# A change to a kernel

A Trainium2 kernel in Tile. Each change is traced through the code before it is run; then its result is given, and at the end why.

## The inputs

From the reference program:

~~~python
D_MODEL = 1024
BATCH = 1
SEQ = 256
DEPTH = 2
A_PAIRS = ((128, 1), (512, 4), (2048, 16))
A_GROUPS = len(A_PAIRS)
A_HEADS = 4
A_HEAD_DIM = 128
A_GROUP_WIDTH = A_HEADS * A_HEAD_DIM
A_QKV_WIDTH = A_GROUPS * A_GROUP_WIDTH
A_OUT = A_GROUP_WIDTH
A_BLOCK = 128
ROPE_THETA = 500000.0
ROT_DIM = A_HEAD_DIM // 4
B_HEAD_DIM = 128
B_HEADS = D_MODEL // B_HEAD_DIM
B_WIDTH = B_HEADS * B_HEAD_DIM
CONV_K = 4
CHUNK = 64
IN_WIDTHS = (A_QKV_WIDTH, A_QKV_WIDTH, A_QKV_WIDTH,
             3 * B_WIDTH,
             B_WIDTH,
             B_HEADS,
             B_HEADS,
             D_MODEL, D_MODEL)
N_IN = int(sum(IN_WIDTHS))
IN_SPLITS = [int(s) for s in np.cumsum(IN_WIDTHS)[:-1]]
D_FF = 2816
N_EXPERTS = 8
TOP_K = 2
D_EXPERT = 3584
N_DENSE = (DEPTH + 1) // 2
N_MOE = DEPTH // 2
DN_ALPHA = (2 * DEPTH) ** 0.25
DN_BETA = (8 * DEPTH) ** -0.25
LN_EPS = 1e-5
RMS_EPS = 1e-6
kernel_name = "hybrid_dilated_attn_gated_deltanet_moe_deepnorm"
~~~

The reference program's inputs, by name, type and shape:

~~~text
x: float32 [1, 256, 1024]
positions: int32 [1, 256]
w_in: float32 [2, 1024, 10768]
conv_w: float32 [2, 4, 3072]
a_log: float32 [2, 8]
dt_bias: float32 [2, 8]
dn_norm_w: float32 [2, 128]
w_branch_a: float32 [2, 512, 1024]
w_branch_b: float32 [2, 1024, 1024]
w_out: float32 [2, 1024, 1024]
ln1_g: float32 [2, 1024]
ln1_b: float32 [2, 1024]
ffn_w_gate: float32 [1, 1024, 2816]
ffn_w_up: float32 [1, 1024, 2816]
ffn_w_down: float32 [1, 2816, 1024]
router_w: float32 [1, 1024, 8]
moe_w_gate: float32 [1, 8, 1024, 3584]
moe_w_up: float32 [1, 8, 1024, 3584]
moe_w_down: float32 [1, 8, 3584, 1024]
ln2_g: float32 [2, 1024]
ln2_b: float32 [2, 1024]
~~~

## The kernel

This version passes the check below. Parts that the changes do not touch are left out, as marked.

~~~python
import math
from contextlib import ExitStack
import numpy as np
import concourse.bass as bass
import concourse.tile as tile
from concourse import mybir
F32 = mybir.dt.float32
F32R = mybir.dt.float32r
BF16 = mybir.dt.bfloat16
I32 = mybir.dt.int32
U32 = mybir.dt.uint32
AF = mybir.ActivationFunctionType
OP = mybir.AluOpType
AX = mybir.AxisListType
PSUM = bass.MemoryType.PSUM
P = 128
D = 1024
S = 256
DEPTH = 2
ALPHA = (2 * DEPTH) ** 0.25
LN_EPS = 1e-5
RMS_EPS = 1e-6
D_FF = 2816
NE = 8
D_EXP = 3584
RANKS = (0, 1, 5, 2, 6, 3, 7, 4)
NARROW = (1, 2, 3, 4)
NEG = -1.0e30
C_QB, C_Z, C_BA, C_GA, C_GB = 4608, 7680, 8704, 8720, 9744
INV_FREQ = (500000.0 ** (-np.arange(0, 32, 2, dtype=np.float64) / 32)).astype(np.float32)
def f32(ap):
    return ap.bitcast(F32)
def hlf(tiles):
    def f(k, t):
        x = tiles[k // 2][:, k % 2]
        return x[:, t * P:(t + 1) * P], x[:, S + t * P:S + (t + 1) * P]
    return f
def trunk_blocks():
    for l in range(DEPTH):
        def sq(key, c0, n=512):
            for kg in range(2):
                yield key + (kg,), "w_in", l, 4 * kg, 4, c0, n
# ... lines 43 to 68 left out
def moe_pieces(nm, c, j):
    first = 12 * c + {"mg": 0, "mu": 4, "md": 8}[nm] + 2 * j
    return first, first + 1
def lay_out(inputs):
    def piece(w, r0, c0, n):
        return w[..., r0 * P:(r0 + 2) * P, c0:c0 + n].reshape(w.shape[:-2] + (2, P, n)).swapaxes(-3, -2).reshape(
            w.shape[:-2] + (P, 2 * n))
# ... lines 76 to 87 left out
class Stream:
    def __init__(self, k, raw, spl):
        self.k, self.raw_cap, self.spl_cap = k, raw, spl
        self.subs = []
        self.key = {}
        self.raw = {}
        self.split = {}
        self.n_dma = 0
        self.n_split = 0
        self.retired = 0
        self.done_subs = set()
        self.share = False
    def caps(self, raw, spl):
        self.raw_cap, self.spl_cap = raw, spl
    def add(self, key, srcs, n, plain=False):
        first = len(self.subs)
        self.subs += [(src, n, plain) for src in srcs]
        self.key[key] = list(range(first, len(self.subs)))
    def dma_to(self, i):
        while self.n_dma <= min(i, len(self.subs) - 1):
            src, n, _ = self.subs[self.n_dma]
            if callable(src):
                src = src()
            t = self.k.k4([P, 2, 512], name="raw")
            self.k.nc.sync.dma_start(t[:, :, :n], src[:, :2 * n].rearrange("p (k n) -> p k n", k=2))
            self.raw[self.n_dma] = t
            self.n_dma += 1
# ... lines 115 to 140 left out
    def use(self, s):
        self.advance(s)
        return self.split[s]
    def retire(self, s):
        self.done_subs.add(s)
        del self.split[s]
        while self.retired in self.done_subs:
            self.done_subs.discard(self.retired)
            self.retired += 1
class Kern:
    def __init__(self, tc, A, out):
        self.tc, self.nc, self.A, self.out = tc, tc.nc, A, out
        self.chains = []
        self.fronts = []
        self.flags = set()
        self.unit = 0
    def add_chain(self, gen, name, gap=2, front=False):
        c = [gen, name, -100, gap]
        if front:
            self.fronts.append(c)
        else:
            self.chains.append(c)
    def step_chain(self, c):
        try:
            r = next(c[0])
        except StopIteration:
            (self.fronts if c in self.fronts else self.chains).remove(c)
            self.flags.add(c[1])
            return True
        if r is not None:
            return False
        c[2] = self.unit
        return True
# ... lines 174 to 186 left out
    def finish(self, names):
        guard = 0
        while not all(n in self.flags for n in names):
            self.unit += 1
            for c in list(self.fronts) + list(self.chains):
                self.step_chain(c)
            guard += 1
            assert guard < 10000, (names, [c[1] for c in self.chains])
    def run(self, gen, n=3):
        for _ in gen:
            self.tick(n)
    def traced(self):
        return self.nc.cur_bb.bb.instructions
    def as_written(self, first):
        last = {}
        for n, ins in enumerate(self.traced()):
            if ins.engine not in (mybir.EngineType.PE, mybir.EngineType.DVE, mybir.EngineType.Activation):
                continue
            if n >= first and ins.engine in last:
                self.tc.add_manual_dep(ins, last[ins.engine].name, mybir.DependencyInfo(
                    mybir.DependencyClass.NoSync, mybir.DependencyReason.DATA), reason="as written")
            last[ins.engine] = ins
    def k4(self, shape, dt=F32, name="k4"):
        return self.sp.tile(shape, dt, name=name, tag="k4", bufs=self.n4)
    def k2(self, shape, dt=F32, name="k2"):
        return self.sp.tile(shape, dt, name=name, tag="k2", bufs=self.n2)
    def xa(self, shape, name):
        return self.mp.tile(shape, F32, name=name, tag="xa", bufs=2)
    def acc(self, name="acc"):
        return self.pp.tile([P, 512], F32, name=name, tag="acc", bufs=4)
    def bg(self, name="bg"):
        return self.pp.tile([P, 512], F32, name=name, tag="bg", bufs=4)
    def small(self, shape, name, bufs=1, dt=F32):
        return self.mp.tile(shape, dt, name=name, tag=name, bufs=bufs)
    def transpose_hl(self, src_blocks, dst, k0, t):
        nc = self.nc
        n = len(src_blocks)
        ps = self.bg("tp")
        for j, b in enumerate(src_blocks):
            nc.tensor.transpose(ps[:, j * P:(j + 1) * P], b, self.ident)
        for j in range(0, n, 2):
            v = ps[:, j * P:(j + 2) * P].rearrange("p (k c) -> p k c", c=P)
            d = dst[(k0 + j) // 2]
            hi = d[:, :, t * P:(t + 1) * P]
            self.last_act = nc.scalar.copy(hi, v)
            self.last_dve = nc.vector.tensor_tensor(d[:, :, S + t * P:S + (t + 1) * P], v, f32(hi), op=OP.subtract)
    def hl(self, kb, name):
        return [self.k4([P, 2, 512], F32R, name=name) for _ in range(kb // 2)]
    def constants(self):
        nc, A = self.nc, self.A
        cp = self.cp
        jp = cp.tile([P, P], I32, name="jp")
        nc.gpsimd.iota(jp, pattern=[[1, P]], base=0, channel_multiplier=-1)
        self.ident = cp.tile([P, P], F32, name="ident")
        nc.vector.tensor_scalar(self.ident, jp[:, :P], 0.0, None, op0=OP.is_equal)
        self.ones = cp.tile([P, P], F32, name="ones")
        nc.vector.memset(self.ones, 1.0)
        self.jp = jp
    def constants2(self):
# ... lines 246 to 248 left out
        self.triU = cp.tile([P, P], F32, name="triU")
        nc.vector.tensor_scalar(self.triU, jp[:, :P], 0.0, None, op0=OP.is_ge)
        self.triS = cp.tile([P, P], BF16, name="triS")
        nc.vector.tensor_scalar(self.triS, jp[:, :P], 0.0, None, op0=OP.is_gt)
        self.ones16 = cp.tile([P, P], BF16, name="ones16")
        nc.vector.memset(self.ones16, 1.0)
        self.mbD = cp.tile([P, P], F32, name="mbD")
        nc.vector.tensor_scalar(self.mbD, jp[:, :P], 0.0, NEG, op0=OP.is_lt, op1=OP.mult)
        self.mhalf = cp.tile([P, 16], F32, name="mhalf")
        nc.vector.memset(self.mhalf, -0.5)
    def masks(self):
# ... lines 260 to 266 left out
        for g, dil in enumerate((1, 4, 16)):
            m = cp.tile([P, S], BF16, name=f"am{g}")
# ... lines 269 to 288 left out
        self.lmask = cp.tile([P, P], BF16, name="lm")
# ... lines 290 to 295 left out
    def rope_tables(self):
        nc, A = self.nc, self.A
# ... lines 298 to 321 left out
        self.cos2 = self.cp.tile([P, 2, 2, 16], F32, name="cos2")
        self.sin2 = self.cp.tile([P, 2, 2, 16], F32, name="sin2")
# ... lines 324 to 327 left out
    def behind(self, *ins):
        es = ExitStack()
        for i in ins:
            es.enter_context(self.tc.issue_after(i.ins))
        return es
    def x_parts(self, t):
        for h in range(2):
            with self.behind(*([self.last_act, self.last_dve] if h or t else [])):
                self.transpose_hl([self.x[t][:, (h * 4 + k) * P:(h * 4 + k + 1) * P] for k in range(4)], self.xhl, h * 4, t)
    def x_late(self):
        for _ in range(2):
            yield
        with self.behind(self.last_pe):
            self.x_parts(1)
    def start_up(self):
        with self.behind(self.last_act, self.last_dve):
            self.prep_layer_small(self.L)
        yield
        with self.behind(self.last_act, self.last_dve):
            self.rope_tables()
        for _ in self.masks():
            yield
    def plan(self):
        W, A = self.W, self.A
        first = 0
        for key, _, _, _, kb, _, n in trunk_blocks():
# ... lines 354 to 356 left out
        def piece(r, j):
            if r == 0:
                return A["moe"][0, j]
            def src():
                if r not in self.reg:
                    self.reg[r] = self.nc.values_load(self.eidi[0:1, r:r + 1], engines=(mybir.EngineType.SP,), min_val=0,
                                                      max_val=NE - 1)
                return A["moe"][bass.ds(self.reg[r], 1), j].rearrange("o p n -> (o p) n")
            return src
        def add(nm, r, c, j):
            W.add((nm, r, c, j), [piece(r, i) for i in moe_pieces(nm, c, j)], 512, nm == "md" and self.plain(r))
# ... lines 368 to 378 left out
    def plain(self, r):
        return r not in NARROW
    def gemm(self, keys, accs, x, first=True, last=True, tiles=(0, 1)):
        nc, W = self.nc, self.W
# ... lines 383 to 398 left out
        nc, W = self.nc, self.W
# ... lines 400 to 416 left out
    def hold(self, groups, accs, x, done, first=True):
        for r in self.gemm_hold(groups, accs, x, first):
            if r is None:
                self.tick()
            else:
                done(r)
    def load_layer_small(self, l, q):
        nc, A = self.nc, self.A
        L = {}
# ... lines 426 to 430 left out
        def bc(v, n):
            return bass.AP(tensor=v.tensor, offset=v.offset, ap=[[0, P], [1, n]])
# ... lines 433 to 438 left out
    def prep_layer_small(self, L):
        nc = self.nc
        L["w16p"] = self.narrow_parts(L["w16"], 16)
        ps = self.bg("cwT")
        nc.tensor.transpose(ps[:, :96], L["cw"], self.ident[:96, :96])
        L["cwT"] = self.small([P, 96], "cwT", 1)
        nc.scalar.copy(L["cwT"], ps[:, :96])
        nc.scalar.activation(L["al"][:, 0], L["al"][:, 0], AF.Exp)
# ... lines 447 to 463 left out
    def narrow_parts(self, w, n):
        nc = self.nc
        p = self.small([P, 8, 2 * n], f"wn{n}", 1, F32R)
        nc.scalar.copy(p[:, :, :n], w)
        nc.vector.tensor_tensor(p[:, :, n:], w, f32(p)[:, :, :n], op=OP.subtract)
        return p
    def beta_decay(self, L):
# ... lines 471 to 505 left out
        G = self.small([P, 2, 8], "G", 1)
# ... lines 507 to 511 left out
        nc.scalar.activation(ex, G, AF.Exp, scale=1.0)
# ... lines 513 to 515 left out
        nc, W = self.nc, self.W
# ... lines 517 to 543 left out
    def conv(self, L, half, part, b, cv):
# ... lines 545 to 547 left out
        y = self.mp.tile([P, S], F32, name="cy", tag="cy", bufs=3)
        th = self.mp.tile([P, S], F32, name="cth", tag="cth", bufs=3)
# ... lines 550 to 552 left out
        nc.scalar.activation(th, y, AF.Tanh, scale=0.5)
# ... lines 554 to 561 left out
    def wait(self, *names):
        while not all(n in self.flags for n in names):
            yield "wait"
    def stats(self, l, L, half):
        nc = self.nc
        yield from self.wait(*[("conv", l, half, p, b) for p in range(2) for b in range(4)], ("bd", l))
        H = [P, 4, P]
# ... lines 569 to 584 left out
        rs = self.small([P, 2, 2, 4], "rs", 2)
# ... lines 586 to 590 left out
        sc = self.small([P, 5, 2, 4], f"sc{half}", 1)
# ... lines 592 to 598 left out
    def pin(self, f, *a, **kw):
        return self.tc.keep_in_program_order(f(*a, **kw))
# ... lines 601 to 604 left out
        def blocks(t, h):
            return bass.AP(tensor=t.tensor, offset=t.offset + h * P, ap=[[n * 4 * P + n, P // n], [4 * P, n], [1, n]])
# ... lines 607 to 609 left out
        A, X, tmp = w[:64, 0], w[:64, 1], tmp[:64]
# ... lines 611 to 617 left out
        for _ in range(self.Y0):
# ... lines 619 to 629 left out
        for _ in range(self.Y1):
# ... lines 631 to 639 left out
        for _ in range(self.Y2):
            yield
    def delta(self, l, L, half, c):
# ... lines 643 to 647 left out
        sc, rs = L["sc", half], L["rs", half]
        H = [P, 4, P]
# ... lines 650 to 669 left out
        LT = self.k2(H, name="LT")
        AT = self.k2(H, name="AT")
# ... lines 672 to 688 left out
        E = self.k2(H, name="E")
# ... lines 690 to 817 left out
    def rope(self, x, L, l, g, part):
# ... lines 819 to 821 left out
        for t in range(2):
            xr = x[:, t].rearrange("p (h d) -> p h d", h=4)[:, :, :32].rearrange("p h (j i) -> p h j i", j=2)
            a = self.mp.tile(A4, F32, name="ra", tag="ra", bufs=2)
            b = self.mp.tile(A4, F32, name="rb", tag="rb", bufs=2)
# ... lines 826 to 840 left out
    def attention(self, l, L, g):
# ... lines 842 to 847 left out
        O = self.k4([P, 2, 512], name="O")
        pr = []
        for t in range(2):
            K = P * (t + 1)
# ... lines 852 to 892 left out
    def combine(self, l, L):
        nc = self.nc
        M = self.small([P, 2, 4], "cM", 1)
# ... lines 896 to 910 left out
        H = [P, 4, P]
# ... lines 912 to 924 left out
    def nat(self, keys, x):
        a = [self.acc("n0"), self.acc("n1")]
        yield from self.gemm(keys, a, x)
        return a
# ... lines 929 to 942 left out
    def gate_gemm(self, l, nm, f, L):
        nc = self.nc
        a = yield from self.nat([((nm, l, f, kg), 4 * kg) for kg in range(2)], hlf(self.xhl))
        for t in range(2):
            if f == 0:
                L[nm, t] = self.k4([P, D], name=nm)
            nc.scalar.activation(L[nm, t][:, f * 512:(f + 1) * 512], a[t], AF.Tanh, scale=0.5)
        yield
# ... lines 951 to 967 left out
    def merge_t(self, L, f, t):
        yield "later"
        if t == 0:
            self.mT += self.hl(4, "mT")
        self.transpose_hl([L["ga", t][:, (f * 4 + k) * P:(f * 4 + k + 1) * P] for k in range(4)], self.mT, f * 4, t)
    def norm_stats(self, t, eps):
        nc = self.nc
        x = self.x[t]
        st = self.small([P, 2, 6], "bnst", 2)
        for h in range(2):
            nc.vector.bn_stats(st[:, h], x[:, h * 512:(h + 1) * 512])
        mv = self.small([P, 4], "bnmv", 2)
        nc.vector.bn_aggr(mv[:, 0:2], st)
        nc.vector.tensor_scalar(mv[:, 2:3], mv[:, 1:2], eps, None, op0=OP.add)
        nc.gpsimd.tensor_tensor(mv[:, 3:4], mv[:, 2:3], self.mhalf[:, 0:1], op=OP.pow)
        return mv
    def layer_norm(self, t, eps, g, b, dst):
        nc = self.nc
        x = self.x[t]
        mv = self.norm_stats(t, eps)
        for h in range(2):
            s = slice(h * 512, (h + 1) * 512)
            nc.vector.scalar_tensor_tensor(x[:, s], x[:, s], mv[:, 0:1], g[:, s], op0=OP.subtract, op1=OP.mult)
            nc.vector.scalar_tensor_tensor(x[:, s], x[:, s], mv[:, 3:4], b[:, s], op0=OP.mult, op1=OP.add)
            self.transpose_hl([x[:, (h * 4 + k) * P:(h * 4 + k + 1) * P] for k in range(4)], dst, h * 4, t)
    def ln_params(self, which, l, q):
        out = []
        for s in "gb":
            t = self.k4([P, D], name="ln" + s)
            v = self.A[f"ln{which}_{s}"][l]
            q.dma_start(t, bass.AP(tensor=v.tensor, offset=v.offset, ap=[[0, P], [1, D]]))
            out.append(t)
        return out
    def layer(self, l):
        nc = self.nc
        L = self.L
# ... lines 1004 to 1011 left out
        if l == 0:
            self.add_chain(self.start_up(), ("start",), 3)
        self.W.caps(*self.CAP_MID)
        self.add_chain(self.beta_decay(L), ("bd", l), 2)
        for half in range(2):
# ... lines 1017 to 1025 left out
        for g in range(3):
            for part in range(1 if g == 0 else 0, 3):
                self.run(self.at_gemm(l, g, part, L))
            if g == 0:
                for f in range(2):
                    self.run(self.z_gemm(l, f, L))
        for nm in ("ga", "gb"):
            for f in range(2):
                self.run(self.gate_gemm(l, nm, f, L))
# ... lines 1035 to 1037 left out
        for f in range(2):
            self.run(self.branch(l, f, L))
        g1, b1 = self.ln_params(1, l, nc.gpsimd)
        self.x = self.load_x(l)
        self.W.caps(*(self.CAP_WO1 if l else self.CAP_WO))
        wa = {t: [self.acc("wo"), self.acc("wo")] for t in range(2)}
        self.finish([("mrg", l, f, t) for f in range(2) for t in range(2)])
        def done(t):
            if l and t == 0:
                self.W.caps(*self.CAP_MOE0)
            for f in range(2):
                xs = self.x[t][:, f * 512:(f + 1) * 512]
                nc.vector.scalar_tensor_tensor(xs, xs, 2.0 * ALPHA, wa[t][f], op0=OP.mult, op1=OP.add)
            self.layer_norm(t, 4 * LN_EPS, g1, b1, self.xhl)
        self.W.share = bool(l)
        self.hold([[(("wo", l, f, kg), 4 * kg) for kg in range(2)] for f in range(2)], wa, hlf(self.mT), done)
    def ffn(self):
# ... lines 1055 to 1058 left out
        for c in range(6):
# ... lines 1060 to 1065 left out
            def up(t, au):
                nc.vector.tensor_tensor(gs[t][:, :n], gs[t][:, :n], au[:, :n], op=OP.mult)
                self.add_chain(self.ffn_t(gs[t], ht, t), ("ffn", c, t), 1, front=True)
            if c == 0:
                a = {t: [self.acc("fg"), self.acc("fu")] for t in range(2)}
                def done(t):
                    nc.scalar.activation(gs[t][:, :n], a[t][0][:, :n], AF.Silu)
                    up(t, a[t][1])
                self.hold(kg_, a, xk, done)
                self.W.caps(*self.CAP_FFN)
            else:
                ag = [self.acc("fg0"), self.acc("fg1")]
                self.run(self.gemm(kg_[0], ag, xk))
                for t in range(2):
                    nc.scalar.activation(gs[t][:, :n], ag[t][:, :n], AF.Silu)
                au = [self.acc("fu0"), self.acc("fu1")]
                self.run(self.gemm(kg_[1], au, xk))
                for t in range(2):
                    up(t, au[t])
        acc = {t: [self.acc("fd"), self.acc("fd")] for t in range(2)}
        g2, b2 = self.ln_params(2, 0, nc.gpsimd)
        hk = hlf(hT)
        for kg in range(4):
            self.finish([("ffn", kg, t) for t in range(2)])
            for f in range(2):
                self.run(self.gemm([(("fd", kg, f), 4 * kg)], {t: acc[t][f] for t in range(2)}, hk, first=(kg == 0),
                                   last=False))
        self.finish([("ffn", kg, t) for kg in (4, 5) for t in range(2)])
        self.W.caps(*self.CAP_FD)
        def done(t):
            for f in range(2):
                xs = self.x[t][:, f * 512:(f + 1) * 512]
                nc.vector.scalar_tensor_tensor(xs, xs, ALPHA, acc[t][f], op0=OP.mult, op1=OP.add)
            self.layer_norm(t, LN_EPS, g2, b2, self.xhl)
            nc.gpsimd.dma_start(self.xd[t * P:(t + 1) * P, :], self.x[t])
        self.hold([[(("fd", kg, f), 4 * kg) for kg in (4, 5)] for f in range(2)], acc, hk, done, first=False)
    def ffn_t(self, g, ht, t):
        nc = self.nc
        yield "later"
        n = 2 * len(ht)
        ps = self.bg("tp")
        for j in range(n):
            nc.tensor.transpose(ps[:, j * P:(j + 1) * P], g[:, j * P:(j + 1) * P], self.ident)
        for j in range(len(ht)):
            v = ps[:, j * S:(j + 1) * S].rearrange("p (k c) -> p k c", c=P)
            hi = ht[j][:, :, t * P:(t + 1) * P]
            nc.scalar.copy(hi, v)
            nc.vector.tensor_tensor(ht[j][:, :, S + t * P:S + (t + 1) * P], v, f32(hi), op=OP.subtract)
    def route(self):
        nc = self.nc
# ... lines 1116 to 1120 left out
        self.ioP = cp.tile([P, P], F32, name="ioP")
        nc.gpsimd.iota(self.ioP, pattern=[[1, P]], base=0, channel_multiplier=0, allow_small_or_imprecise_dtypes=True)
        self.ioL = cp.tile([P, 2, 64], F32, name="ioL")
# ... lines 1124 to 1133 left out
        for t in range(2):
# ... lines 1135 to 1143 left out
            nc.scalar.copy(hi, self.x[t])
            nc.vector.tensor_tensor(lo, self.x[t], f32(hi), op=OP.subtract)
            self.xn[0].append(hi)
            self.xn[1].append(lo)
# ... lines 1148 to 1158 left out
        pw = self.small([P, 2, 2], "pw")
        nc.vector.tensor_tensor(pw[:, :, 1], mx[:, :, 1], mx[:, :, 0], op=OP.subtract)
        nc.scalar.activation(pw[:, :, 1], pw[:, :, 1], AF.Exp)
        nc.vector.tensor_scalar(pw[:, :, 0], pw[:, :, 1], 1.0, None, op0=OP.add)
# ... lines 1163 to 1165 left out
        for t in range(2):
            nc.vector.tensor_tensor(gt[:, t], sel[:, t], first[:, t], op=OP.subtract)
            nc.vector.tensor_scalar(gt[:, t], gt[:, t], pw[:, t, 1:2], None, op0=OP.mult)
            nc.vector.scalar_tensor_tensor(gt[:, t], first[:, t], pw[:, t, 0:1], gt[:, t], op0=OP.mult, op1=OP.add)
# ... lines 1170 to 1178 left out
        m8 = self.small([P, 2, 8, 8], "m8")
        row, col = lambda a: a[:, :, None].to_broadcast(E8), lambda a: a[:, None, :].to_broadcast(E8)
        nc.vector.tensor_tensor(m8[:, 0], col(cnt[:, 1]), row(cnt[:, 1]), op=OP.is_lt)
        nc.vector.tensor_reduce(cnt[:, 2], m8[:, 0], axis=AX.X, op=OP.add)
        rank = m8[:, 1]
        nc.vector.tensor_tensor(rank, row(io8), col(cnt[:, 2]), op=OP.is_equal)
        def by_rank(dst, v):
            nc.vector.tensor_tensor(m8[:, 0], rank, col(v), op=OP.mult)
            nc.vector.tensor_reduce(dst, m8[:, 0], axis=AX.X, op=OP.add)
# ... lines 1188 to 1204 left out
        nc.vector.tensor_reduce(self.cap, m8[:, 0], axis=AX.X, op=OP.add)
        nc.vector.tensor_tensor(cnt[:, 0], cnt[:, 0], self.cap, op=OP.subtract)
        nc.vector.tensor_reduce(cnt[:, 1, 0:1], cnt[:, 0], axis=AX.X, op=OP.max)
        nc.vector.tensor_scalar(cnt[:, 1, 0:1], cnt[:, 1, 0:1], 0.0, None, op0=OP.max)
# ... lines 1209 to 1212 left out
    def place(self, i):
        nc = self.nc
        self.Pt[i] = Pt = self.k2([P, 2, 2, P], F32R, name="Pt")
        for r in RANKS[max(2 * i - 1, 0):2 * i + 1]:
            for t in range(2):
                nar = r in NARROW
                nc.vector.tensor_scalar(Pt[:, t, 0 if nar else 1], self.ioL if nar else self.ioP, self.rk[:, t, r:r + 1],
                                        None, op0=OP.is_equal)
    def gather(self, i):
# ... lines 1222 to 1224 left out
        nar, wide = i > 0, i < 4
        c0, c1 = 0 if nar else P, 2 * P if wide else P
        ranks = RANKS[max(2 * i - 1, 0):2 * i + 1]
        for r in ranks:
            if r in NARROW:
                xn = self.xe[r] = self.k4([P, 8, P], F32R, name="xen")
            else:
                xw = self.xe[r] = [self.k4([P, 4, S], F32R, name="xe") for _ in range(2)]
        n = c1 - c0
        for d in range(8):
# ... lines 1235 to 1242 left out
            if i:
                yield from self.lag(6)
            if nar:
                nc.scalar.copy(xn[:, d].rearrange("p (j c) -> p j c", j=2), v[:, :, :64])
# ... lines 1247 to 1250 left out
    def slots(self, r):
        nc = self.nc
        i = (RANKS.index(r) + 1) // 2
        yield from self.wait(("route",))
        if i:
            yield from self.wait(("gather", i))
        if r != RANKS[0] and r != RANKS[1]:
            yield from self.wait(*[("scat", RANKS[RANKS.index(r) - 2], f) for f in range(2)])
        yield from self.take()
        ps = self.bg("PT")
        pe = f32(self.Pt[i])[:, :, 0 if r in NARROW else 1]
        for t in range(2):
            nc.tensor.transpose(ps[:, t * P:(t + 1) * P], pe[:, t], self.ident)
        for t in range(2):
            nc.tensor.matmul(ps[:, S:S + 8], lhsT=pe[:, t], rhs=self.gt[:, t], start=(t == 0), stop=(t == 1))
        yield from self.lag()
        PT = self.mp.tile([P, S], F32R, name="PT", tag="PT", bufs=2)
        gs = self.small([P, 1], "gs", 2)
# ... lines 1269 to 1272 left out
        yield
    def lag(self, n=None):
        for _ in range(self.LAG if n is None else n):
            yield "later"
    def take(self):
        while self.taken:
            yield "wait"
        self.taken = True
    def hidden(self, res, key):
        nc = self.nc
        nar = key[0] in NARROW
        m = 64 if nar else P
        def folded(a, dst):
            if not nar:
                return a
            nc.scalar.copy(dst[:64], a[64:])
            nc.vector.tensor_tensor(dst[:64], dst[:64], a[:64], op=OP.add)
            return dst[:64]
        yield from self.lag()
        g = self.k2([P, 512], name="mgs")
        a = folded(res["mg"], g)
        if nar:
            yield from self.lag(2)
        nc.scalar.activation(g[:m], a, AF.Silu)
        while "mu" not in res:
            yield "later"
        yield from self.lag()
        u = folded(res["mu"], self.k2([P, 512], name="mus") if nar else None)
        nc.vector.tensor_tensor(g[:m], g[:m], u, op=OP.mult)
        yield from self.hidden_t(g[:m], key)
    def hidden_t(self, h, key):
        nc = self.nc
        m = 64 if key[0] in NARROW else P
        yield from self.lag(3)
        ps = self.bg("ht")
        for j in range(4):
            o, cs = ps[:, j * m:(j + 1) * m], slice(j * P, (j + 1) * P)
            if isinstance(h, list):
                for t in range(2):
                    nc.tensor.matmul(o, lhsT=h[t][:, cs], rhs=f32(self.Pt[0])[:, t, 1], start=(t == 0), stop=(t == 1))
            else:
                nc.tensor.transpose(o, h[:, cs], self.ident[:m, :m])
        v = ps[:, :4 * m].rearrange("p (k c) -> p k c", c=m)
        yield from self.lag()
        if self.plain(key[0]):
            self.ht[key] = ht = self.k2([P, 4, P], name="htp")
            nc.scalar.copy(ht, v)
            return
        ht = self.k2([P, 4, P], F32R, name="htn")
        nc.scalar.copy(ht[:, :, :m], v)
        nc.vector.tensor_tensor(ht[:, :, m:], v, f32(ht)[:, :, :m], op=OP.subtract)
        self.ht[key] = ht
    def scatter(self, e, f, oe):
        nc = self.nc
        PT, gs = self.PT[e]
        yield from self.lag()
        hi = self.k2([P, 512], F32R, name="oh")
        lo = self.k2([P, 512], F32R, name="ol")
        nc.scalar.activation(hi, oe, AF.Copy, scale=gs)
        nc.vector.scalar_tensor_tensor(lo, oe, gs, f32(hi), op0=OP.mult, op1=OP.subtract)
        self.flags.add(("oh", e, f))
        yield
        for t in range(2):
            yield from self.take()
            ps = self.bg("sc")
            nc.tensor.matmul(ps, lhsT=PT[:, t * P:(t + 1) * P], rhs=hi, start=True, stop=False)
            nc.tensor.matmul(ps, lhsT=PT[:, t * P:(t + 1) * P], rhs=lo, start=False, stop=True)
            yield from self.lag()
            ys = self.x[t][:, f * 512:(f + 1) * 512]
            nc.vector.tensor_tensor(ys, ys, ps, op=OP.add)
            self.taken = False
            yield
    def down(self, r, c, fs=(0, 1)):
        if c == 0:
            i = RANKS.index(r)
            if i and fs[0] == 0:
                self.finish([("oh", RANKS[i - 1], f) for f in range(2)])
            if fs[0] == 0:
                self.oe = {}
            for f in fs:
                self.oe[f] = self.bg("oe")
        self.finish([("ht", r, c)])
        ht = self.ht[r, c]
        for f in fs:
            keys, ends = [(("md", r, c, f), 0)], dict(first=(c == 0), last=(c == 6))
            if r in NARROW:
                yield from self.packed(keys, self.oe[f], lambda k: ht[:, k], **ends)
            else:
                yield from self.unsplit(keys, self.oe[f], lambda k: ht[:, k], **ends)
            if c == 6:
                self.add_chain(self.scatter(r, f, self.oe[f]), ("scat", r, f), 1)
    def packed(self, keys, o, x, first=True, last=True):
        nc, W = self.nc, self.W
        subs = [(s, k0) for key, k0 in keys for k0, s in zip(range(k0, 99, 2), W.key[key])]
        for i, (s, k0) in enumerate(subs):
            hi, lo, kb, n = W.use(s)
            for kk in range(kb):
                end = i == len(subs) - 1 and kk == kb - 1
                nc.tensor.matmul(o, lhsT=x(k0 + kk), rhs=hi[:, kk], start=first and i == 0 and kk == 0, stop=False)
                nc.tensor.matmul(o, lhsT=x(k0 + kk), rhs=lo[:, kk], start=False, stop=last and end)
                if kk == kb - 1:
                    W.retire(s)
                yield
    def unsplit(self, keys, o, x, first=True, last=True):
        nc, W = self.nc, self.W
        subs = [(s, k0) for key, k0 in keys for k0, s in zip(range(k0, 99, 2), W.key[key])]
        for i, (s, k0) in enumerate(subs):
            w, _, kb, n = W.use(s)
            for kk in range(kb):
                end = i == len(subs) - 1 and kk == kb - 1
                nc.tensor.matmul(o, lhsT=x(k0 + kk), rhs=w[:, kk], start=first and i == 0 and kk == 0, stop=last and end)
                if kk == kb - 1:
                    W.retire(s)
                yield
    def expert(self, r, c, nm):
        a = self.acc(nm)
        keys = [((nm, r, c, kg), 4 * kg) for kg in range(2)]
        x = self.xe[r]
        if r in NARROW:
            yield from self.packed(keys, a, lambda k: x[:, k])
        else:
            yield from self.gemm(keys, {0: a}, lambda k, t: (x[k // 4][:, k % 4, :P], x[k // 4][:, k % 4, P:]), tiles=(0,))
        return a
    def dense(self):
        nc = self.nc
        xk = hlf(self.xhl)
        keys = [[((nm, 0, 0, kg), 4 * kg) for kg in range(2)] for nm in ("mg", "mu")]
        g = [self.k2([P, 512], name="mgd") for _ in range(2)]
        a = {t: [self.acc("mg")] for t in range(2)}
        def done(t):
            nc.scalar.activation(g[t], a[t][0], AF.Tanh, scale=0.5)
            nc.vector.scalar_tensor_tensor(g[t], g[t], 1.0, a[t][0], op0=OP.add, op1=OP.mult)
        self.hold(keys[:1], a, xk, done)
        self.W.share = False
        self.W.caps(*self.CAP_MOE)
        b = [self.acc("mu") for _ in range(2)]
        self.run(self.gemm(keys[1], b, xk))
        for t in range(2):
            nc.vector.scalar_tensor_tensor(g[t], g[t], 0.5, b[t], op0=OP.mult, op1=OP.mult)
        self.finish([("route",)])
        self.add_chain(self.hidden_t(g, (0, 0)), ("ht", 0, 0), 1, front=True)
    def moe(self):
        nc = self.nc
        self.Pt, self.xe, self.PT, self.ht = {}, {}, {}, {}
        self.taken = False
        self.add_chain(self.route(), ("route",), 1)
        self.dense()
        first = len(self.traced())
        for i, r in enumerate(RANKS):
            self.add_chain(self.slots(r), ("slots", r), 1)
            for c in range(0 if i else 1, 7):
                if i % 2 == 0 and c == 2 and i < NE - 1:
                    self.add_chain(self.gather(i // 2 + 1), ("gather", i // 2 + 1), 1)
                if c == 0 and i % 2 == 1:
                    self.finish([("gather", i // 2 + 1)])
                res = {}
                def go(nm):
                    res[nm] = yield from self.expert(r, c, nm)
                self.run(go("mg"))
                self.add_chain(self.hidden(res, (r, c)), ("ht", r, c), 1, front=True)
                self.run(go("mu"))
                if i:
                    self.run(self.down(RANKS[i - 1], c))
        for f in range(2):
            for c in range(7):
                self.run(self.down(RANKS[-1], c, (f,)))
        self.finish([("scat", r, f) for r in range(NE) for f in range(2)])
        self.as_written(first)
        self.overflow()
        g2, b2 = self.ln_params(2, 1, nc.sync)
        self.last_norm(g2, b2)
    def last_norm(self, g, b):
        nc = self.nc
        mv = [self.norm_stats(t, LN_EPS) for t in range(2)]
        for t in range(2):
            x = self.x[t]
            nb = self.small([P, 1], "nb", 2)
            nc.vector.scalar_tensor_tensor(nb, mv[t][:, 0:1], -1.0, mv[t][:, 3:4], op0=OP.mult, op1=OP.mult)
            for h in range(2):
                s = slice(h * 512, (h + 1) * 512)
                nc.scalar.activation(x[:, s], x[:, s], AF.Identity, bias=nb, scale=mv[t][:, 3:4])
                nc.vector.tensor_tensor(x[:, s], x[:, s], g[:, s], op=OP.mult)
                (nc.vector if h else nc.gpsimd).tensor_tensor(x[:, s], x[:, s], b[:, s], op=OP.add)
                nc.sync.dma_start(self.out[0, t * P:(t + 1) * P, s], x[:, s])
    def overflow(self):
        tc, nc, A = self.tc, self.nc, self.A
        n = nc.values_load(self.cnti[0:1, 0:1], min_val=0, max_val=S)
        rk = self.small([P, 2, 8], "rk2")
        gt = self.small([P, 2, 8], "gt2")
        tm = self.small([P, 2, 2, 8], "rt2")
        nc.vector.tensor_tensor(rk, self.rk0, self.cap[:, None, :].to_broadcast([P, 2, 8]), op=OP.subtract)
        nc.vector.tensor_copy(gt, self.gt0)
        with tc.If(n > 0):
            with tc.For_i(0, NE, 1) as e:
                def load(nm, c, half):
                    ts = [self.k4([P, 2, 512], name="raw") for _ in range(2)]
                    for j, t in zip(moe_pieces(nm, c, half), ts):
                        nc.sync.dma_start(t, A["moe"][bass.ds(e, 1), j].rearrange("o p (k n) -> p (o k) n", k=2))
                    return ts
                p2 = self.k4([P, 2, P], name="p2")
                for t in range(2):
                    nc.vector.tensor_scalar(p2[:, t], self.ioP, rk[:, t, 0:1], None, op0=OP.is_equal)
                ps = self.bg("PT")
                for t in range(2):
                    nc.tensor.transpose(ps[:, t * P:(t + 1) * P], p2[:, t], self.ident)
                for t in range(2):
                    nc.tensor.matmul(ps[:, S:S + 1], lhsT=p2[:, t], rhs=gt[:, t, 0:1], start=(t == 0), stop=(t == 1))
                pt = self.k4([P, S + 1], name="pt2")
                nc.vector.tensor_copy(pt, ps[:, :S + 1])
                xe = self.k4([P, 8, P], name="xe2")
                for d in range(8):
                    ps = self.bg("xe")
                    for j in range(2):
                        for t in range(2):
                            nc.tensor.matmul(ps[:, :P], lhsT=f32(self.xn[j][t])[:, d * P:(d + 1) * P], rhs=p2[:, t],
                                             start=(j == 0 and t == 0), stop=(j == 1 and t == 1))
                    nc.vector.tensor_copy(xe[:, d], ps[:, :P])
                oe = [self.bg("oe"), self.bg("oe")]
                for c in range(7):
                    a = {}
                    for nm in ("mg", "mu"):
                        a[nm] = self.acc(nm)
                        for kg in range(2):
                            wt = load(nm, c, kg)
# ... lines 1497 to 1503 left out
                    for j in range(4):
                        nc.tensor.transpose(ps[:, j * P:(j + 1) * P], g[:, j * P:(j + 1) * P], self.ident)
                    ht = self.k2([P, 4, P], name="ht2")
                    nc.scalar.copy(ht, ps.rearrange("p (k c) -> p k c", c=P))
                    for f in range(2):
                        wt = load("md", c, f)
                        for kk in range(4):
                            nc.tensor.matmul(oe[f], lhsT=ht[:, kk], rhs=wt[kk // 2][:, kk % 2], start=(c == 0 and kk == 0),
                                             stop=(c == 6 and kk == 3))
                for f in range(2):
                    o = self.k2([P, 512], name="o2")
                    nc.vector.tensor_scalar(o, oe[f], pt[:, S:S + 1], None, op0=OP.mult)
                    for t in range(2):
                        ps = self.bg("sc")
                        nc.tensor.matmul(ps, lhsT=pt[:, t * P:(t + 1) * P], rhs=o, start=True, stop=True)
                        ys = self.x[t][:, f * 512:(f + 1) * 512]
                        nc.vector.tensor_tensor(ys, ys, ps, op=OP.add)
                for j, v in enumerate((rk, gt)):
                    nc.vector.tensor_copy(tm[:, j], v)
                    nc.vector.tensor_copy(v[:, :, 0:7], tm[:, j, :, 1:8])
    def load_x(self, l):
        x = [self.xa([P, D], f"x{t}") for t in range(2)]
        for t in range(2):
            src = self.A["x"][0] if l == 0 else self.xd
            self.nc.gpsimd.dma_start(x[t], src[t * P:(t + 1) * P, :])
        return x
    def build(self):
        tc, nc, A = self.tc, self.nc, self.A
        self.n4, self.n2 = 36, 16
        self.Y0, self.YK, self.Y1, self.Y2 = 2, 3, 4, 3
        self.CAP_MID = (6, 4)
        self.CAP_WO = (6, 9)
        self.CAP_FFN = (8, 5)
        self.CAP_FD = (6, 7)
        self.CAP_WO1 = (9, 10)
        self.CAP_MOE0 = (12, 5)
        self.CAP_MOE = (14, 5)
        self.LAG = 9
        with ExitStack() as es:
            self.cp = es.enter_context(tc.tile_pool(name="consts", bufs=1))
            self.mp = es.enter_context(tc.tile_pool(name="misc", bufs=1))
            self.pp = es.enter_context(tc.tile_pool(name="psum", bufs=1, space=PSUM))
            xd = es.enter_context(tc.tile_pool(name="xd", bufs=1, space=bass.MemoryType.DRAM))
            self.xd = xd.tile([S, D], F32, name="xd")
            hc = [(h, c) for h in range(2) for c in range(2)]
            self.lx = {k: xd.tile([P, 4 * P], F32, name=f"lx{k[0]}{k[1]}") for k in hc}
            self.dx = {k: xd.tile([P, 4 * P], F32, name=f"dx{k[0]}{k[1]}") for k in hc}
            self.sp = es.enter_context(tc.tile_pool(name="slots", bufs=1))
            self.W = Stream(self, 6, 6)
            self.plan()
            self.x = [self.xa([P, D], f"x{t}") for t in range(2)]
            for h in range(2):
                nc.sync.dma_start(self.x[0][:, h * 512:(h + 1) * 512], A["x"][0, :P, h * 512:(h + 1) * 512])
            self.W.dma_to(1)
            nc.sync.dma_start(self.x[1], A["x"][0, P:, :])
            self.W.dma_to(3)
            self.L = self.load_layer_small(0, nc.sync)
            self.pos = self.small([P, 2], "pos", 1, I32)
            with nc.allow_non_contiguous_dma(reason="positions"):
                nc.sync.dma_start(self.pos, A["positions"][0].rearrange("(t p) -> p t", p=P))
            self.xhl = self.hl(8, "xhl")
            self.bT = [None, None]
            self.constants()
            self.x_parts(0)
            self.constants2()
# ... lines 1569 to 1573 left out
_INS = ["x", "positions", "conv_w", "a_log", "dt_bias", "dn_norm_w", "ln1_g", "ln1_b", "router_w", "ln2_g", "ln2_b"]
def kernel(**inputs):
# ... lines 1576 to 1582 left out
    for name in _INS + ["w_ba", "trunk", "moe"]:
        a = np.ascontiguousarray(inputs[name])
        arrays["in_" + name] = a
        aps[name] = nc.dram_tensor("in_" + name, a.shape, mybir.dt.from_np(a.dtype), kind="ExternalInput").ap()
    out = nc.dram_tensor("out_x", (1, S, D), F32, kind="ExternalOutput").ap()
    with tile.TileContext(nc) as tc:
        Kern(tc, aps, out).build()
    r = run_bass_kernel_spmd(nc, [arrays], core_ids=[0])
    return r.results[0]["out_x"]
~~~

## The check

Each version is built for the chip and then run in the instruction-level simulator with its race detector on. The run must end, and the outputs must be finite and agree with the reference within bounds. A version can fail by a data race, a semaphore race, a deadlock, NaN or inf, wrong values, a read of memory that it has not written, or a refusal by the build. The simulator fills memory that was never written with NaN and refuses most reads of bytes that still belong to an earlier tile. Tile gives a tile its slot at its first write; tiles of one tag take their slots in the order in which the code first writes them, while other ready work may be reordered; a deadlock over slots is found when the kernel is built.

## Change 1, to the kernel above

~~~diff
--- before.py
+++ after.py
@@ -1331,6 +1331,8 @@
         nc.scalar.activation(hi, oe, AF.Copy, scale=gs)
         nc.vector.scalar_tensor_tensor(lo, oe, gs, f32(hi), op0=OP.mult, op1=OP.subtract)
         self.flags.add(("oh", e, f))
+        if e == RANKS[-1] and f == 0:
+            yield from self.lag(6)
         yield
         for t in range(2):
             yield from self.take()
@@ -1426,6 +1428,8 @@
                 if c == 0 and i % 2 == 1:
                     self.finish([("gather", i // 2 + 1)])
                 res = {}
+                if (i, c) == (NE - 1, 6):
+                    self.W.caps(*self.CAP_END[0])
                 def go(nm):
                     res[nm] = yield from self.expert(r, c, nm)
                 self.run(go("mg"))
@@ -1433,26 +1437,42 @@
                 self.run(go("mu"))
                 if i:
                     self.run(self.down(RANKS[i - 1], c))
+        self.W.caps(*self.CAP_END[1])
         for f in range(2):
             for c in range(7):
+                if (f, c) == (1, 2):
+                    g2, b2 = self.ln_params(2, 1, nc.gpsimd)
                 self.run(self.down(RANKS[-1], c, (f,)))
         self.finish([("scat", r, f) for r in range(NE) for f in range(2)])
         self.as_written(first)
         self.overflow()
-        g2, b2 = self.ln_params(2, 1, nc.sync)
         self.last_norm(g2, b2)
     def last_norm(self, g, b):
         nc = self.nc
-        mv = [self.norm_stats(t, LN_EPS) for t in range(2)]
-        for t in range(2):
-            x = self.x[t]
-            nb = self.small([P, 1], "nb", 2)
-            nc.vector.scalar_tensor_tensor(nb, mv[t][:, 0:1], -1.0, mv[t][:, 3:4], op0=OP.mult, op1=OP.mult)
-            for h in range(2):
-                s = slice(h * 512, (h + 1) * 512)
-                nc.scalar.activation(x[:, s], x[:, s], AF.Identity, bias=nb, scale=mv[t][:, 3:4])
-                nc.vector.tensor_tensor(x[:, s], x[:, s], g[:, s], op=OP.mult)
-                (nc.vector if h else nc.gpsimd).tensor_tensor(x[:, s], x[:, s], b[:, s], op=OP.add)
+        st = self.small([P, 2, 2], "lnst")
+        nm = self.small([P, 4], "lnnm")
+        junk = self.k2([P, 512], name="lnj")
+        h_ = [slice(h * 512, (h + 1) * 512) for h in range(2)]
+        x = self.x[1]
+        for h, s in enumerate(h_):
+            nc.scalar.activation(junk, x[:, s], AF.Identity, accum_out=st[:, 0, h:h + 1])
+        mv = self.norm_stats(0, LN_EPS)
+        nc.vector.tensor_tensor(nm[:, 0:1], st[:, 0, 0:1], st[:, 0, 1:2], op=OP.add)
+        nc.vector.tensor_scalar(nm[:, 0:1], nm[:, 0:1], 1.0 / D, None, op0=OP.mult)
+        nc.vector.tensor_scalar(nm[:, 1:2], nm[:, 0:1], -1.0, None, op0=OP.mult)
+        for h, s in enumerate(h_):
+            nc.scalar.activation(junk, x[:, s], AF.Square, bias=nm[:, 1:2], accum_out=st[:, 1, h:h + 1])
+        rs = [mv[:, 3:4], nm[:, 3:4]]
+        for t in range(2):
+            x, mean = self.x[t], (mv if t == 0 else nm)[:, 0:1]
+            for s in h_:
+                nc.vector.scalar_tensor_tensor(x[:, s], x[:, s], mean, g[:, s], op0=OP.subtract, op1=OP.mult)
+            if t == 1:
+                nc.vector.tensor_tensor(nm[:, 2:3], st[:, 1, 0:1], st[:, 1, 1:2], op=OP.add)
+                nc.vector.tensor_scalar(nm[:, 2:3], nm[:, 2:3], 1.0 / D, LN_EPS, op0=OP.mult, op1=OP.add)
+                nc.gpsimd.tensor_tensor(nm[:, 3:4], nm[:, 2:3], self.mhalf[:, 0:1], op=OP.pow)
+            for s in h_:
+                nc.vector.scalar_tensor_tensor(x[:, s], x[:, s], rs[t], b[:, s], op0=OP.mult, op1=OP.add)
                 nc.sync.dma_start(self.out[0, t * P:(t + 1) * P, s], x[:, s])
     def overflow(self):
         tc, nc, A = self.tc, self.nc, self.A
@@ -1538,6 +1558,7 @@
         self.CAP_WO1 = (9, 10)
         self.CAP_MOE0 = (12, 5)
         self.CAP_MOE = (14, 5)
+        self.CAP_END = ((8, 5), (6, 8))
         self.LAG = 9
         with ExitStack() as es:
             self.cp = es.enter_context(tc.tile_pool(name="consts", bufs=1))
~~~

### Trace

1. Hunks, in the diff's order.
- `scatter`: for the last rank and f = 0, six "later" yields are added after `self.flags.add(("oh", e, f))`. This touches the lifetimes of `oh`/`ol` (tag k2) and when `sc` (tag bg) is taken.
- `moe`, (i, c) == (7, 6): `W.caps(8, 5)`. This touches how far the k4 weight stream runs ahead.
- `moe`, before the closing `down` loops: `W.caps(6, 8)`. At (f, c) == (1, 2), `ln_params(2, 1, nc.gpsimd)` writes two k4 tiles, and the later call on `nc.sync` goes away.
- `last_norm`: rewritten. New tags are `lnst` [P,2,2] and `lnnm` [P,4], plus `junk` in k2. Tag `nb` is gone.
- `build`: `CAP_END` is defined.

2. The scatter lag. RANKS[-1] is 4. In the closing loops, `down(4, 6, (0,))` adds the chain `scatter(4, 0, oe[0])`. Both readers of `oe`, namely the ACT copy into `hi` and the DVE subtract into `lo`, stand before the new yields. So the bg bank of `oe[0]` is not held longer.

Could the lag hold the `taken` lock? `yield from self.take()` comes after it, so during the six yields the chain holds no lock. Could `finish` spin? It calls `step_chain` on every chain each round whether or not "later" came back, so six rounds use up the lag, far under `guard < 10000`. The flag ("scat", 4, 0) still arrives.

3. Does the longer life of `hi`/`lo` overrun the 16 k2 slots? Tiles live in the second closing loop are: ht[4, 0..6], seven, since f = 1 still reads them; `oh`/`ol` of rank 4, f = 0, two. At its end f = 1 adds two more, making 11. If both scatters of rank 7 were still open, four more give 15. `Pt[4]` is read by `slots(4)`, which feeds `self.PT[4]` before the scatter starts. The `mgs`/`mus` tiles of chunk 6 are consumed before ("ht", 4, 6), which `down` finishes before chunk 6. Even the pessimistic 15 fits in 16, and the lag adds no new tile.

4. Bank pressure in bg, four slots. `oe[1]` is written at f = 1, c = 0; `oe[0]` is read out when its scatter starts. The `sc` tiles of the lagged chain come one at a time under `taken`. Worst case is oe[0], oe[1] and one `sc`, plus a possible last `sc` of rank 7 serialised by the same lock. Each of these banks holds one 512-column fp32 tile with one group, so these groups never share a bank. Closed by the bufs=4 of `bg`.

5. Caps. `advance` is left out, so how the caps bound the stream is not shown. What can be formed: the running setting is (14, 5), and a narrow split yields `hi, lo`. Counting two k4 tiles per split, that is 14 + 10 = 24. (8, 5) gives 18; (6, 8) gives 6 + 16 = 22, and with the two new LN tiles 24, equal to the setting in use before. Are the splits k4-sized? `rhs=hi[:, kk]` with 512 columns and kb up to 2 gives [P,2,512] fp32, 4 KiB, which is the k4 shape.

At the point of insertion, older k4 users have also thinned out: no further gather follows, and the wide `xe` of ranks 0 and 5 are past their last read. Rank 4 keeps a single `xen`. Peak k4 demand therefore does not rise.

6. Lowering the raw cap mid-flight: could subtiles already loaded exceed the cap and be lost? `dma_to` only moves `n_dma` forward and `self.raw` keeps each tile by index; `use` calls `advance(s)` and then reads `split[s]`. A lower cap can only stop prefetch, as far as the printed lines show. `caps` itself only assigns two numbers, and the kernel already lowers it from CAP_MOE0's neighbours to other values (for example CAP_FFN (8, 5) to CAP_FD (6, 7)).

7. The moved `ln_params`. Its first writes are two Pool-queue DMAs of [P, 1024] fp32 into [P, D] tiles, 4 KiB, with no cast, and the source step 0 is a repeated read. The Trainium skill allows a DMA source to repeat; only destinations must name each element once.

Slot order: g2 and b2 come after the raw tiles already traced and before later ones. A slot they wait for is freed by matmuls or splits earlier in the code, none of which reads g2. So no cycle closes through the PE/ACT/DVE order that `as_written` adds; that function skips Pool and SP instructions.

8. Survival of g2/b2 through `overflow`. Inside the For_i, live k4 tiles are p2, pt2, xe2, a few `raw` pairs, the `xn` tiles if they are k4, and now g2/b2: well under 36. Being tiles that are still to be read in `last_norm`, they are released only after their last accessor, so no loop tile can take their slots. The data landing is waited on by Tile's dependency from the DMA to the DVE read. `x`, written before and within the If, is carried the same way.

9. `last_norm` reads before writes. `st[:, 0, 0:1]` and `[1:2]` are the accumulator outputs of two Identity ACTIVATEs over x[1]; both columns are written before the DVE add. `nm[:, 0:1]` is sum, then times 1/D: the mean. `nm[:, 1:2]` is minus the mean. Square with that bias gives (x − mean)², summed into `st[:, 1, 0]` and `[1]`. `nm[:, 2:3]` is their sum / D + eps, and `nm[:, 3:4]` the pow with `mhalf` = −0.5, on Pool, all in SBUF. Every column of nm is written before its read. The list `rs` only holds views, so taking `nm[:, 3:4]` early reads nothing.

Does the accumulator carry over between ACTIVATEs? The skill's activation-table page describes it as the sum along the free dim of the instruction's results, bitwise matched on hardware; each call here has its own output column.

10. Hazard: x[1] is overwritten by DVE at t = 1 while ACT still squares it. Tile orders the write behind both Square reads, as both are traced earlier. `junk` is rewritten four times by ACT alone and never read. DVE's add into `nm[:, 2:3]` reads `st[:, 1]` after the accumulator writes, which Tile tracks as a cross-engine dependency.

11. Arithmetic: ((x − mean)·g)·rstd + b for both t, matching `layer_norm`. For t = 0, `mv[:, 0:1]` and `mv[:, 3:4]` are mean and rstd. The centred square keeps the variance accurate in fp32. Output stores sit in the second `for s in h_`, so all four [128, 512] pieces are written after their final update.

12. Operands and space. Scalars are [P,1] fp32 from SBUF partition 0 up; Pool touches no PSUM. Identity and Square are activation functions the Trainium skill places among the cheap ones or in its list. Two small tags replace the two `nb` buffers; padded alike, growth is nil. `lnst` and `lnnm` are new names among the printed tags.

13. Weighing. No fault was met. The riskiest access is the early write of g2/b2 into k4 while the stream still runs; it is closed by the lowered `CAP_END`, which offsets the two slots, with `advance` unseen as the remaining doubt. Forecast: the version should run and agree with the reference.

Verdict before the run: it passes the check (chance of passing: 84 in 100).

### Result

The version deadlocked.

~~~text
DeadlockException: Deadlock detected!
Tile p2_17782 (needed by I-17769, BassTileConditionalBlock from kernel.py::1485) is waiting for a slot of tag 'k4' of pool 'slots' (bufs=36); only 6 of that tag's slots are held (by lnb_17672, lng_17670, xnh_9687, xnh_9728, xnl_9688, xnl_9729), but this control-flow block can't start until as many are free as its body uses.
If the tiles on a line above must be live at the same time, raise bufs= for their tag or give some of them another tag.
  line 1609, in kernel: with tile.TileContext(nc) as tc:
~~~

## Trying a fix

The message says that the conditional block of `overflow` cannot start: of 36 `k4` slots, 6 stay held, by two `xnh`, two `xnl`, and `lng` and `lnb`. That leaves 30. Change 1 set it off by moving `ln_params` ahead of `overflow`; without it, 4 were held and 32 free. Both parameter tiles wait for `last_norm`, after the block, so waiting frees neither. The body asks for much: `load` makes two fresh tiles, six times per chunk over seven chunks, 84, plus `p2`, `pt2`, `xe2`. The reservation likely grows to what was free before. A repair can shrink that demand and keep the early load. Fewer or separate slots risk the trunk or the SBUF total; reusing four raw pairs inside the body costs neither.

~~~diff
--- before.py
+++ after.py
@@ -1485,6 +1485,8 @@
         with tc.If(n > 0):
             with tc.For_i(0, NE, 1) as e:
+                raws = [[self.k4([P, 2, 512], name="raw") for _ in range(2)] for _ in range(4)]
                 def load(nm, c, half):
-                    ts = [self.k4([P, 2, 512], name="raw") for _ in range(2)]
+                    raws.append(raws.pop(0))
+                    ts = raws[-1]
                     for j, t in zip(moe_pieces(nm, c, half), ts):
                         nc.sync.dma_start(t, A["moe"][bass.ds(e, 1), j].rearrange("o p (k n) -> p (o k) n", k=2))
~~~

The printed body now names eight raw tiles plus `p2`, `pt2` and `xe2`, 11 in all against 30 free; even one or two further `k4` tiles per chunk in the left-out lines would fit. Each rewrite of a raw tile waits for the matmuls that read it, all earlier in the code, so no cycle forms. Space does not grow. Remaining risks are a reservation counted otherwise and a fault in the new `last_norm` that the deadlock hid; both look small. Chance of passing: 85 in 100.

The patched version passed the check.

The run confirms that shrinking the body's demand lets the block start with `lng` and `lnb` held; the patched version was not run on a chip. It cures the fault, keeping the early load. The body's loads now share eight raw tiles. The old body named 84, which had to share the tag's free slots, so fewer loads can now be ahead of the matmuls. The message shows only that the old demand was above the 30 free slots, not its exact value; "likely grows to what was free before" remains a guess, as does the count for left-out lines. That the matmuls of `mg` and `mu` read each raw pair before it is written again also rests on the left-out lines 1497 to 1503.

## Why change 1 failed

The deciding rule stands in the message: "this control-flow block can't start until as many are free as its body uses". A tile written before the block and read only after it, because its reader works on what the block writes, takes a slot from that room; where too few are left for the body, the wait cannot end. Before the change, `ln_params(2, 1, nc.sync)` followed `self.overflow()`, so the two parameter tiles took their slots only after the block.

On a chip. The build stops while the instructions are being ordered, so no program exists and nothing reaches a chip.

The trace in hindsight. Step 8 went wrong. It looked at the right place, then wrote "a few `raw` pairs, the `xn` tiles if they are k4, and now g2/b2: well under 36". It estimated what is live at one moment and never counted the loads that the body could use slots for. The patched version shows that this count decides: with the raw tiles reused, the same two held tiles do no harm. The same step's remark that g2/b2 are released only after their last accessor in `last_norm` is true, and it is what keeps the block waiting.

Step 7's "So no cycle closes" covered only the weight stream, not the conditional block behind it. Step 13 named g2/b2 as the riskiest access but closed it with `CAP_END`, which sets the stream caps and does nothing for the body of `overflow`. Step 5's "Peak k4 demand therefore does not rise" weighed only the weight stream and the older users at the point of insertion, not the slots held when the conditional block is to start. The trace named no fault at all.

To carry over. When a change moves a tile's first write ahead of a control-flow block, such as `tc.If`, while its reader stays behind it, subtract that tile and the others held across the block from the tag's bufs, and compare the rest with the slots the body uses, not with what seems live at one moment.
